# Two-layer block with convolution, mLSTM and attention branches and gated FFN

A Trainium2 kernel in Tile, and a series of changes to it. Each change is traced through the code, then its result is given.

Two layers run over 512 tokens and 256 context columns; each layer mixes a convolution, an mLSTM and an attention branch and then applies a gated FFN in groups of hidden blocks. `Weights.take` streams weight blocks in the order of `plan`, and ScalarE and GpSimd split each into a high and a low part, which `proj` multiplies in three matmuls per block and column segment. SBUF tiles come from tagged families with fixed slot counts, such as `t3` with 3, `AC` with 4, `P` with 4 and `C` with 8, and matmul results land in three PSUM families of two slots each. The modulation vectors in `mods` are produced by the generators `ada` and `ada_dve`, which wait in `pending` and advance one `yield` per `background` step. The framework derives semaphores and slot releases from the order in which the code issues reads and writes, so a value must be issued before its reader.

## The inputs

The reference program's inputs, by name, type and shape:

~~~text
x: float32 [1, 512, 1024]
c: float32 [1, 1024]
ctx: float32 [1, 256, 1024]
c_ctx: float32 [1024]
ada_w: float32 [2, 1024, 6144]
ada_b: float32 [2, 6144]
norm1_w: float32 [2, 1024]
norm2_w: float32 [2, 1024]
w_in: float32 [2, 1024, 8976]
branch_gate_b: float32 [2, 3072]
conv_dw_w: float32 [2, 31, 512]
conv_dw_b: float32 [2, 512]
conv_ln_w: float32 [2, 512]
conv_ln_b: float32 [2, 512]
w_conv_out: float32 [2, 512, 1024]
mlstm_gate_b: float32 [2, 16]
mlstm_norm_w: float32 [2, 1024]
w_mlstm_out: float32 [2, 1024, 1024]
q_norm_w: float32 [2, 64]
k_norm_w: float32 [2, 64]
w_attn_out: float32 [2, 512, 1024]
w_out: float32 [2, 1024, 1024]
ffn_w_up: float32 [2, 1024, 5632]
ffn_conv_w: float32 [2, 3, 5632]
ffn_conv_b: float32 [2, 5632]
ffn_w_down: float32 [2, 2816, 1024]
~~~

## The kernel

This version passes the check below. Parts that the changes do not touch are left out, as marked.

~~~python
from contextlib import ExitStack
import numpy as np
import concourse.bass as bass
import concourse.tile as tile
from concourse import mybir
F32 = mybir.dt.float32
F32R = mybir.dt.float32r
I32 = mybir.dt.int32
AF = mybir.ActivationFunctionType
ALU = mybir.AluOpType
AX = mybir.AxisListType
PSUM = bass.MemoryType.PSUM
DRAM = bass.MemoryType.DRAM
D = 1024
KC = D // 128
L = 512
C = 256
T = L + C
DEPTH = 2
EPS = 1e-6
CONV = 512
TAPS = 31
HALF = TAPS // 2
NH = 4
HD = 256
AH = 8
DFF = 2816
NF = DFF // 128
GRID_W = 64
GP = HALF + L + HALF + C + HALF
CW = L + HALF + C
XO, CO = HALF, HALF + L + HALF
NEG = -1e30
O_CONV, O_Q, O_K, O_V, O_O = 0, 1024, 2048, 3072, 4096
O_G, O_AQ, O_AK, O_AV, O_BG = 5120, 5136, 5648, 5776, 5904
FGROUPS = [4, 4, 4, 4, 2, 4]
SKEW = 1
UNIT = 8
SUB = 4
HEAD_MIX = "g0 c g1 o0 g2 o1 q y n v"
LAST_MIX = "g0 o0 g1 o1 g2 b x0 x1 s y b n s"
OUT_MIX = {5: "k b", 7: "a b"}
GATES = [(w, m) for w in (1, 0, 2) for m in range(KC)]
AT_Q = (0, 3)
def span(a, n=128):
    return tuple(range(a, a + n))
def ffn_order():
    out, waiting, i = [], None, 0
    for n in FGROUPS:
        for j in range(n):
            if j == min(SKEW, n - 1) and waiting:
                out.append(waiting)
                waiting = None
            out.append(("up", i + j, 1))
        if waiting:
            out.append(waiting)
        waiting = ("down", i, n)
        i += n
    return out + [waiting]
def plan():
    out = []
    def cols8(m, cols, ks=range(KC)):
        for k in ks:
            out.append((m, k * 128, cols))
    def qk(h):
        for base in (O_Q, O_K):
            for j in range(2):
                cols8("w_in", span(base + h * HD + j * 128))
    def val(h):
        for k in range(KC):
            for j in range(2):
                out.append(("w_in", k * 128, span(O_V + h * HD + j * 128)))
    def conv(i):
        cols8("w_in", span(O_CONV + i * 128))
        cols8("w_in", span(O_CONV + CONV + i * 128))
# ... lines 76 to 85 left out
    def query(c):
        cols8("w_in", span(O_AQ + c * 64, 64) + span(O_AQ + (c + 4) * 64, 64))
    gates = iter(GATES)
    def gate_of():
        g = next(gates, None)
        if g:
            cols8("w_in", span(O_BG + g[0] * D + g[1] * 128))
    def conv_out(m):
        cols8("w_conv_out", span(m * 128), range(4))
# ... lines 95 to 131 left out
    for kind, a, n in ffn_order():
        if kind == "up":
            cols8("ffn_w_up", span(a * 128))
            cols8("ffn_w_up", span(DFF + a * 128))
            continue
        for _ in range(2 if a + n == NF else 1):
            for m in range(KC):
                for i in range(a, a + n):
                    out.append(("ffn_w_down", i * 128, span(m * 128)))
    return out
PARS = dict(n1=(0, 8), adab=(8, 48), n2=(56, 8), cb=(64, 4), gb=(68, 1), qw=(69, 1), kw=(70, 1), fw0=(71, 66), fb0=(137, 22),
            bg=(159, 24), cw=(183, 124), lnw=(307, 4), lnb=(311, 4), mnw=(315, 8), fw1=(323, 66), fb1=(389, 22))
NPAR, NPRE, NHALF = 411, 56, 159
def layout(inp):
    f = {k: np.asarray(v) for k, v in inp.items()}
    x, ctx = f["x"][0], f["ctx"][0]
    arr = {}
    arr["xt"] = np.ascontiguousarray(np.concatenate([x, ctx], 0).T.reshape(KC, 128, T))
    cc = np.zeros((128, KC, 2), np.float32)
    cc[:, :, 0] = f["c"][0].reshape(KC, 128).T
    cc[:, :, 1] = f["c_ctx"].reshape(KC, 128).T
    arr["cc"] = cc
    blocks = plan()
    nu = len(blocks) // UNIT
    ws = np.zeros((DEPTH, nu, 128, UNIT, 128), np.float32)
    for l in range(DEPTH):
        for b, (m, r, cols) in enumerate(blocks):
            w = f[m][l]
            if m == "w_attn_out":
                rows = list(range(r * 64, r * 64 + 64)) + list(range((r + 4) * 64, (r + 4) * 64 + 64))
                blk = w[rows][:, list(cols)]
            elif cols[0] + 127 == cols[-1]:
                blk = w[r:r + 128, cols[0]:cols[0] + 128]
            else:
                blk = np.zeros((128, 128), np.float32)
# ... lines 167 to 173 left out
    par = np.zeros((DEPTH, 128, NPAR), np.float32)
    def put(l, name, a):
        o, n = PARS[name]
        par[l, :, o:o + n] = a
    for l in range(DEPTH):
        cols = lambda v: v.reshape(-1, 128).T
        put(l, "n1", cols(f["norm1_w"][l]))
        put(l, "n2", cols(f["norm2_w"][l]))
        put(l, "adab", cols(f["ada_b"][l]))
        put(l, "bg", cols(f["branch_gate_b"][l]))
        put(l, "cw", f["conv_dw_w"][l].reshape(TAPS, 4, 128).transpose(2, 1, 0).reshape(128, 124))
        put(l, "cb", cols(f["conv_dw_b"][l]))
        put(l, "lnw", cols(f["conv_ln_w"][l]))
        put(l, "lnb", cols(f["conv_ln_b"][l]))
        g = f["mlstm_gate_b"][l]
        gb = np.zeros((128, 1), np.float32)
        for i, p in ((0, 0), (1, 64), (2, 32), (3, 96)):
            gb[p:p + 4, 0] = g[4 * i:4 * i + 4]
        put(l, "gb", gb)
        put(l, "mnw", cols(f["mlstm_norm_w"][l]))
        put(l, "qw", np.concatenate([f["q_norm_w"][l]] * 2)[:, None])
        put(l, "kw", np.concatenate([f["k_norm_w"][l]] * 2)[:, None])
        fw, fb = f["ffn_conv_w"][l].reshape(3, 2 * NF, 128).transpose(2, 1, 0), cols(f["ffn_conv_b"][l])
        for i in range(2):
            put(l, f"fw{i}", fw[:, i * NF:i * NF + NF].reshape(128, 66))
            put(l, f"fb{i}", fb[:, i * NF:i * NF + NF])
    arr["par"] = par
    i128 = np.eye(128, dtype=np.float32)
    bd = np.kron(np.eye(2), np.ones((64, 1))).astype(np.float32)
    t, s = np.meshgrid(np.arange(128), np.arange(128))
    mf = np.where(t >= s, 0.0, NEG).astype(np.float32)
    mb = np.where(t <= s, 0.0, NEG).astype(np.float32)
# ... lines 206 to 216 left out
    col = np.tile(np.arange(GRID_W, dtype=np.float32), L // GRID_W)
    ang = np.concatenate([row[:, None] * inv, col[:, None] * inv], 1).astype(np.float32)
    cos, sin = np.cos(ang).T, np.sin(ang).T
    arr["rope"] = np.stack([np.concatenate([cos] * 4, 0), np.concatenate([sin, -sin] * 2, 0)], 1).astype(np.float32)
    return arr
NSEL = 3 * 128 + 3
HURRY = 3000
IDLE = -4000
SOON = 500
class Weights:
    def __init__(self, tc, dram, l, pool, blocks):
        self.tc, self.nc, self.dram, self.l, self.pool = tc, tc.nc, dram, l, pool
        self.blocks, self.pos = blocks, 0
    def take(self, n):
        nc = self.nc
        out = []
        for _ in range(n):
            b = self.pos
            with self.tc.high_priority(offset=HURRY if self.l or b >= RAW * UNIT else 0):
                if b % UNIT == 0:
                    self.raw = self.pool.tile([128, UNIT * 128], F32, tag="raw", bufs=RAW, name=f"raw{self.l}_{b}")
                    nc.sync.dma_start(out=self.raw, in_=self.dram[self.l, b // UNIT].rearrange("p u m -> p (u m)"))
                if b % SUB == 0:
                    o = (b % UNIT) * 128
                    src = self.raw[:, o:o + SUB * 128]
                    self.hi = self.pool.tile([128, SUB * 128], F32R, tag="wh", name=f"wh{self.l}_{b}")
                    self.lo = self.pool.tile([128, SUB * 128], F32R, tag="wl", name=f"wl{self.l}_{b}")
                    nc.scalar.activation(out=self.hi, in_=src, func=AF.Copy)
                    nc.gpsimd.tensor_tensor(out=self.lo, in0=src, in1=self.hi.bitcast(F32), op=ALU.subtract)
            out.append((self.hi, self.lo, (b % SUB) * 128))
            self.pos += 1
        return out
RAW = 3
def build(tc, A, dbg=None):
# ... lines 251 to 253 left out
    with ExitStack() as es:
        cp = es.enter_context(tc.tile_pool(name="cst", bufs=1))
        xp = es.enter_context(tc.tile_pool(name="xp", bufs=8))
        wp = es.enter_context(tc.tile_pool(name="wp", bufs=3))
        tp = es.enter_context(tc.tile_pool(name="tp", bufs=1))
        dp = es.enter_context(tc.tile_pool(name="dp", bufs=1, space=DRAM))
        pp = es.enter_context(tc.tile_pool(name="pp", bufs=2, space=PSUM))
        uid = [0]
        def nm(s):
            uid[0] += 1
            return f"{s}_{uid[0]}"
        def alloc(tag, bufs, w, dt=F32):
            return tp.tile([128, w], dt, tag=tag, name=nm(tag), bufs=bufs)
        def big():
            return xp.tile([128, T], F32, tag="big", name=nm("big"))
        def t3(w=T):
            return alloc("t3", 3, w)
        def sg2():
            return alloc("sig", 2, T)
        def tb(dt=F32, w=T):
            return alloc("B", 8, w, dt)
        def tcc(dt=F32, w=T):
            return alloc("C", 8, w, dt)
        def tac(w, dt=F32):
            return alloc("AC", 4, w, dt)
        def tgl(w, dt=F32):
            return alloc("G", 2, w, dt)
        def mm():
            return pp.tile([128, 1024], F32, tag="mm", name=nm("mm"))
        def sm(w=512):
            return pp.tile([128, w], F32, tag="sm", name=nm("sm"))
        def pv(w=512):
            return pp.tile([128, w], F32, tag="pv", name=nm("pv"))
        def debug(name, ap):
            if dbg is not None and name in dbg:
                sp.dma_start(out=A["dbg_" + name], in_=ap)
        def copy(out, in_):
            act.activation(out=out, in_=in_, func=AF.Copy)
        def gated(out, v, t):
            dve.scalar_tensor_tensor(out=out, in0=t, scalar=1.0, in1=v, op0=ALU.add, op1=ALU.mult)
        def lo_part(out, src, hi, eng=None):
            (eng or dve).tensor_tensor(out=out, in0=src, in1=hi.bitcast(F32), op=ALU.subtract)
        cc = cp.tile([128, KC, 2], F32, name="cc")
        sp.dma_start(out=cc, in_=A["cc"])
        cst = cp.tile([128, NSEL + 16], F32, name="cst")
# ... lines 299 to 304 left out
        for l in range(DEPTH):
            p_ = cp.tile([128, NPRE], F32, name=f"pre{l}")
            sp.dma_start(out=p_, in_=A["par"][l, :, 0:NPRE])
            pre.append(p_)
        cs = cp.tile([128, KC, 32], F32, name="cs")
        dve.memset(cs, 0.0)
        unit = cp.tile([128, 33], F32, name="unit")
        pool.memset(unit, 0.0)
        pool.memset(unit[:, 1:2], 1.0)
        csg = cp.tile([128, KC, 2], F32, name="csg")
        act.activation(out=csg, in_=cc, func=AF.Sigmoid)
        dve.tensor_tensor(out=cs[:, :, 0:2], in0=csg, in1=cc, op=ALU.mult)
        eps = cp.tile([128, 1], F32, name="eps")
        dve.memset(eps, EPS)
        def layer_pars(l):
            p_ = tp.tile([128, NPAR - NPRE], F32, tag="par", name=nm("par"), bufs=1)
            sp.dma_start(out=p_, in_=A["par"][l, :, NPRE:NPAR])
            pars.append(p_)
            a_ = p_[:, NHALF - NPRE:]
            pool.tensor_scalar(out=a_, in0=a_, scalar1=0.5, scalar2=None, op0=ALU.mult)
        mods = [cp.tile([128, 48, 2], F32, name=f"mod{l}") for l in range(DEPTH)]
        def par(l, name, i=0, n=1):
            o = PARS[name][0] + i
            return pre[l][:, o:o + n] if o < NPRE else pars[l][:, o - NPRE:o - NPRE + n]
        def ada(l, vec, first=False):
            acc = pv()
            for k in range(KC):
                if first:
                    rs = [tb(w=512), tcc(w=512)]
                    for i in range(2):
                        sp.dma_start(out=rs[i], in_=A["aw"][l, vec, k, :, 512 * i:512 * i + 512])
                    cols = [rs[g // 2][:, (g % 2) * 256:(g % 2) * 256 + 256] for g in range(4)]
                else:
                    r = wp.tile([128, 1024], F32, tag="raw", bufs=RAW, name=nm("ada"))
                    sp.dma_start(out=r, in_=A["aw"][l, vec, k])
                    cols = [r[:, g * 256:g * 256 + 256] for g in range(4)]
                for g in range(4):
                    pe.matmul(acc[32 * g:32 * g + 32, 0:256], cs[:, k, :], cols[g],
                              start=(k == 0), stop=(k == KC - 1), tile_position=(0, 32 * g))
                yield
            ada_end(l, vec, acc)
            yield
        def ada_end(l, vec, acc):
            tr = sm()
            for j in range(2):
                row = alloc("rd", RD, 128)
                act.activation(out=row, in_=acc[:, 128 * j:128 * j + 128], func=AF.Copy)
                pe.matmul(tr[:, 8 * j:8 * j + 8], row, sel, start=True, stop=True)
            dve.tensor_tensor(
                out=mods[l][:, vec * 8:vec * 8 + 8, :].rearrange("p (g j) s -> p g j s", g=4),
                in0=tr[:, 0:16].rearrange("p (j g s) -> p g j s", j=2, g=4),
                in1=par(l, "adab", vec * 8, 8).rearrange("p (g j o) -> p g j o", g=4, o=1).to_broadcast([128, 4, 2, 2]),
                op=ALU.add)
        def ada_dve(l, vec, streams=2):
            accs = [[alloc("P", PB, 512) for _ in range(2)] for _ in range(streams)]
            for k in range(KC):
                r = wp.tile([128, 1024], F32, tag="raw", bufs=RAW, name=nm("ada"))
                sp.dma_start(out=r, in_=A["aw"][l, vec, k])
                for q in range(streams):
                    for j in range(2):
                        r_, a_ = r[:, 512 * j:512 * j + 512], accs[q][j]
                        if k == 0:
                            dve.tensor_scalar(out=a_, in0=r_, scalar1=cs[:, k, q:q + 1], scalar2=None, op0=ALU.mult)
                        else:
                            dve.scalar_tensor_tensor(out=a_, in0=r_, scalar=cs[:, k, q:q + 1], in1=a_, op0=ALU.mult, op1=ALU.add)
                    yield
            acc = pv()
            for q in range(streams):
                for g in range(4):
                    pe.matmul(acc[32 * g:32 * g + 32, 0:256], unit[:, 1 - q:33 - q],
                              accs[q][g // 2][:, (g % 2) * 256:(g % 2) * 256 + 256],
                              start=(q == 0), stop=(q == streams - 1), tile_position=(0, 32 * g))
            ada_end(l, vec, acc)
            yield
        pending = []
        def background(n=1):
            for _ in range(n):
                while pending:
                    try:
                        next(pending[0])
                        break
                    except StopIteration:
                        pending.pop(0)
        def background_all():
            while pending:
                background()
        X, XC = (0, L, 0), (L, C, 1)
        XA, XB = (0, L // 2, 0), (L // 2, L // 2, 0)
        def ones_sum(src, a, n):
            ps = sm()
            for i, s_ in enumerate(src):
                pe.matmul(ps[:, 0:n], one.to_broadcast([128, 128]), s_[:, a:a + n], start=(i == 0),
                          stop=(i == len(src) - 1))
            return ps
        def spread(src, w, row=0):
            r = sm()
            for g in range(4):
                pe.matmul(r[:, g * w:g * w + w], ident[:, 32 * g + row:32 * g + row + 1].to_broadcast([128, 128]), src[:, 0:w],
                          start=True, stop=True)
            return r
        def row_sums(srcs, a, w):
            ps = sm()
            for i, s_ in enumerate(srcs):
                for g in range(4):
                    pe.matmul(ps[32 * g:32 * g + 32, 0:w], one.to_broadcast([128, 32]), s_[:, a + g * w:a + g * w + w],
                              start=(i == 0), stop=(i == len(srcs) - 1), tile_position=(0, 32 * g))
            return ps
        def rsqrt(sums, scale, room, newton):
            y, v, a, b = room
            if not newton:
# ... lines 415 to 429 left out
        def rstd(srcs, a, n, cnt, newton):
            w = n // 4
            ps = row_sums(srcs, a, w)
            s_ = srcs[-1]
            return spread(rsqrt(ps[:, 0:w], 1.0 / cnt, [s_[:, a + i * w:a + i * w + w] for i in range(4)], newton), w)
# ... lines 435 to 452 left out
        class Norm:
            def __init__(self, l, nw, sc0, sh0):
                self.l, self.sc0, self.sh0, self.nw = l, sc0, sh0, nw
                self.acc = alloc("rs", 2, T)
                self.last = {}
                self.amul = None
                self.hs = []
            def square(self, k, x, seg):
                o, n, s = seg
                if k == 0:
                    act.activation(out=self.acc[:, o:o + n], in_=x[:, o:o + n], func=AF.Square)
                    return
                q = t3()
                act.activation(out=q[:, o:o + n], in_=x[:, o:o + n], func=AF.Square)
                if k < KC - 1:
                    dve.tensor_tensor(out=self.acc[:, o:o + n], in0=self.acc[:, o:o + n], in1=q[:, o:o + n], op=ALU.add)
                else:
                    self.last[seg] = q
            def scale_early(self, xs, seg):
                o, n, s = seg
                r = rstd([self.acc, self.last[seg]], o, n, D, NEWTON[0])[:, 0:n]
                for k in range(KC):
                    dve.tensor_tensor(out=xs[k][:, o:o + n], in0=xs[k][:, o:o + n], in1=r, op=ALU.mult)
            def apply(self, xs, seg, scaled=False):
                o, n, s = seg
                l = self.l
                if self.amul is None:
                    self.amul = tp.tile([128, KC, 2], F32, tag="amul", name=nm("amul"), bufs=2)
                    for q in range(2):
                        dve.scalar_tensor_tensor(out=self.amul[:, :, q], in0=mods[l][:, self.sc0:self.sc0 + KC, q],
                                                 scalar=1.0, in1=par(l, self.nw, 0, KC), op0=ALU.add, op1=ALU.mult)
                    for k in range(KC):
                        self.hs.append((xp.tile([128, T], F32R, tag="hh", name=nm("hh")),
                                        xp.tile([128, T], F32R, tag="hl", name=nm("hl"))))
                if not scaled:
                    r = rstd([self.acc, self.last[seg]], o, n, D, NEWTON[0])[:, 0:n]
                for k in range(KC):
                    hh, hl = self.hs[k]
                    y = t3()[:, o:o + n]
                    if not scaled:
                        dve.tensor_tensor(out=y, in0=xs[k][:, o:o + n], in1=r, op=ALU.mult)
                    act.activation(out=y, in_=xs[k][:, o:o + n] if scaled else y, func=AF.Identity,
                                   scale=self.amul[:, k, s:s + 1], bias=mods[l][:, self.sh0 + k, s:s + 1])
                    if k in DVE_HI:
                        dve.tensor_copy(hh[:, o:o + n], y)
                    else:
                        copy(hh[:, o:o + n], y)
                    lo_part(hl[:, o:o + n], y, hh[:, o:o + n], dve if k in DVE_LO else pool)
        def proj(wts, hs, sts, segs=None):
            ps = mm()
            n_k = len(wts)
            for o, n, s in sts:
                so = o if segs is None else segs[s]
                for k, ((wh, wl, j), (hh, hl)) in enumerate(zip(wts, hs)):
                    for i, (w_, h_) in enumerate(((wh, hh), (wh, hl), (wl, hh))):
                        first = k == 0 and i == 0 and o % 512 == 0
                        pe.matmul(ps[:, o:o + n], w_[:, j:j + 128], h_[:, so:so + n], start=first,
                                  stop=(k == n_k - 1 and i == 2), skip_group_check=True)
            return ps
        def split(src, w, make, eng=None):
            hi, lo = make(), make()
            copy(hi[:, 0:w], src)
            lo_part(lo[:, 0:w], src, hi[:, 0:w], eng)
            return hi, lo
        xscr = dp.tile([KC, 128, T], F32, name="xscr")
# ... lines 518 to 532 left out
        for l in range(DEPTH):
# ... lines 534 to 537 left out
            W = Weights(tc, A["ws"], l, wp, blocks)
            hs = norm.hs
            def qk_proj(h):
                parts = []
                for which in range(2):
                    w, sts = (tq, own) if which == 0 else (T, both)
                    for j in range(2):
                        ps = proj(W.take(KC), hs, sts)
                        parts.append(split(ps[:, 0:w], w, lambda: tb(F32R)))
                        background()
                return parts[0:2], parts[2:4]
            gp = proj(W.take(KC), hs, both)
            if l == 0:
                pending += [ada(0, i) for i in (2, 4, 3, 5) if i not in ADA_LATE]
            q, k = qk_proj(0)
            with tc.high_priority(offset=SOON):
                gb = par(l, "gb")
                def rows(back):
                    out = []
                    for (no, n), so in (((0, L), C), ((L, C), 0)):
                        nat = slice(no, no + n)
                        if back:
                            nat = slice(no + n - 1, no - 1 if no else None, -1)
                        out.append((nat, slice(so, so + n)))
                    return out
                dirs = [(slice(0, 32), nat, sc) for nat, sc in rows(False)]
                dirs += [(slice(32, 36), nat, sc) for nat, sc in rows(True)]
                R = slice(0, 36)
                li, z, e, u, ln, lf, ms, g = [tcc() for _ in range(8)]
                for P_, nat, sc in dirs:
                    act.activation(out=li[P_, sc], in_=gp[P_, nat], func=AF.Identity, bias=gb[P_])
                act.activation(out=z[R, :], in_=gp[64:100, 0:T], func=AF.Identity, bias=gb[64:100])
                act.activation(out=e[R, :], in_=z[R, :], func=AF.Abs)
                act.activation(out=e[R, :], in_=e[R, :], func=AF.Exp, scale=-1.0)
                dve.tensor_scalar(out=u[R, :], in0=e[R, :], scalar1=1.0, scalar2=None, op0=ALU.add)
                act.activation(out=ln[R, :], in_=u[R, :], func=AF.Ln)
# ... lines 574 to 590 left out
                rdram = dp.tile([36, T], F32, name=f"rows{l}")
                act.dma_start(out=rdram, in_=rr[R, :])
                emt = tp.tile([128, T // 256, 128], F32, tag="emt", name=nm("emt"))
# ... lines 594 to 599 left out
                NB = T // 128
# ... lines 601 to 621 left out
                bias = tp.tile([128, 8, 21], F32, tag="bias", name=nm("bias"))
# ... lines 623 to 632 left out
                def scan_block(nat, dr):
                    if dr == 0:
                        return nat - 4 if nat >= 4 else nat + 2
                    return 5 - nat
                def bcol(dr, h, key, query):
                    j, b = scan_block(key, dr), scan_block(query, dr)
                    c_ = j if j == b else 6 + offs[b - j] + j
                    return bias[:, dr * 4 + h, c_:c_ + 1]
# ... lines 641 to 779 left out
            def apply_v(parts, v):
                vh, vl = v
                ps = pv()
                for ki, (key, p_) in enumerate(parts):
                    ph, pl = p_[:, 0:256], p_[:, 256:512]
                    for dd in range(2):
                        vo = (key % 3) * 256 + dd * 128
                        for i, (v_, b_) in enumerate(((vh, ph), (vh, pl), (vl, ph))):
                            pe.matmul(ps[:, dd * 256:dd * 256 + 256], v_[key // 3][:, vo:vo + 128], b_,
                                      start=(ki == 0 and i == 0 and dd == 0), stop=(ki == len(parts) - 1 and i == 2),
                                      skip_group_check=True)
                return ps
            def o_gate(j):
                ps = proj(W.take(KC), hs, own)
                t = alloc("rs", 2, T)
                act.activation(out=t[:, 0:tq], in_=ps[:, 0:tq], func=AF.Tanh, scale=0.5)
                return t
            gates, sgs = iter(GATES), []
            def bgate():
                g = next(gates, None)
                if g is None:
                    return
                ps = proj(W.take(KC), hs, own)
                t = sg2()
                act.activation(out=t[:, 0:tq], in_=ps[:, 0:tq], func=AF.Tanh, scale=0.5, bias=par(l, "bg", g[0] * 8 + g[1]))
                sgs.append(t)
# ... lines 806 to 826 left out
            def chunk(c_):
                t = tgl(T) if c_ < 2 else tb() if c_ == 2 else alloc("rs", 2, T)
                ocs.append(qk_norm(proj(W.take(KC), hs, own), own, par(l, "qw"), t, c_ > 1))
# ... lines 830 to 835 left out
                def value(grp, parts):
                    ps = apply_v(parts, v)
                    o = grp[0] * 128
                    for dd in range(2):
                        copy(ht[dd][:, o:o + 256], ps[:, dd * 256:dd * 256 + 256])
# ... lines 841 to 887 left out
            mg = []
            csegs = [(o, 0 if s == 0 else L + HALF, n) for o, n, s in own]
            s01, q01 = alloc("rs", 2, T), alloc("rs", 2, T)
            for o, a, n in csegs:
                for i in range(1, 4):
                    dve.tensor_tensor(out=s01[:, o:o + n], in0=s01[:, o:o + n] if i > 1 else cacc[0][:, a:a + n],
                                      in1=cacc[i][:, a:a + n], op=ALU.add)
                mps = ones_sum([s01], o, n)
                for i in range(4):
                    dve.scalar_tensor_tensor(out=cacc[i][:, a:a + n], in0=mps[:, 0:n], scalar=-1.0 / CONV,
                                             in1=cacc[i][:, a:a + n], op0=ALU.mult, op1=ALU.add)
                for i in range(4):
                    t = q01 if i == 0 else t3()
                    act.activation(out=t[:, o:o + n], in_=cacc[i][:, a:a + n], func=AF.Square)
                    if i:
                        dve.tensor_tensor(out=q01[:, o:o + n], in0=q01[:, o:o + n], in1=t[:, o:o + n], op=ALU.add)
                r_ = rstd([q01], o, n, CONV, NEWTON[2])
                for i in range(4):
                    dve.tensor_tensor(out=cacc[i][:, a:a + n], in0=cacc[i][:, a:a + n], in1=r_[:, 0:n], op=ALU.mult)
            if l == 0:
                pending += [ada_dve(0, i) for i in ADA_LATE]
            for m in range(KC):
                ps = proj(W.take(KC), ogs, own)
                background(OBG if m >= OB0 else 0)
                t = big()
                gated(t[:, 0:tq], ps[:, 0:tq], sgs[m][:, 0:tq])
                mg.append(t)
                for step in OUT_MIX.get(m, "b").split():
                    if step[0] == "x":
                        chunk(int(step[1]))
                    elif step == "k":
                        kn = qk_norm(proj(W.take(KC), hs, both), both, par(l, "kw"), t3())
                    elif step == "a":
                        avp = proj(W.take(KC), hs, both)
                        av = t3()
                        copy(av, avp[:, 0:T])
                    elif step == "b":
                        bgate()
# ... lines 926 to 929 left out
            for v_ in range(2):
                own_, oth = slice(64 * v_, 64 * v_ + 64), slice(64 - 64 * v_, 128 - 64 * v_)
                a = tb(F32R)
                copy(a[own_, :], kn[own_, :])
# ... lines 934 to 941 left out
            vt = [tb(F32R).rearrange("p (b n) -> p b n", n=192) for _ in range(3)]
            for i, (lo_, hi_, val) in enumerate(((0, 4, 1.0), (0, 2, 1.0), (2, 4, 0.0), (0, 4, 0.0))):
                t = vt[(0, 1, 1, 2)[i]]
                pool.memset(t[:, lo_:hi_, 64:128].bitcast(F32), val)
            def vblock(b, low):
                i = 6 * low + b
                return vt[i // 4][:, i % 4, :]
            for i in range(3):
# ... lines 950 to 952 left out
                    pe.matmul(tps[:, b * 128:b * 128 + 128], av[:, c0:c0 + 128], ident, start=True, stop=True)
                src = tps[:, 0:256].rearrange("p (b v x) -> p b v x", b=2, v=2)
                bh, bl = [vt[j // 4][:, j % 4:j % 4 + 2, :].rearrange("p b (g x) -> p b g x", x=64)[:, :, 0:3:2, :]
                          for j in (2 * i, 6 + 2 * i)]
                copy(bh, src)
                lo_part(bl, src, bh)
            def branch_out(m, src, sg):
                ps = proj(W.take(4), src, own)
                t = t3()
                gated(t[:, 0:tq], ps[:, 0:tq], sg[:, 0:tq])
                pool.tensor_tensor(out=mg[m][:, 0:tq], in0=mg[m][:, 0:tq], in1=t[:, 0:tq], op=ALU.add)
            def queries(qn, v_):
                own_, oth = slice(64 * v_, 64 * v_ + 64), slice(64 - 64 * v_, 128 - 64 * v_)
                o0 = 64 - 64 * v_
                q1, q2 = tcc(F32R), tcc(F32R)
                copy(q1[own_, 0:tq], qn[own_, 0:tq])
                copy(q1[oth, 0:tq], qn[own_, 0:tq])
                pool.memset(q2[oth, 0:tq].bitcast(F32), 0.0)
                lo_part(q2[own_, 0:tq], qn[own_, 0:tq], q1[own_, 0:tq])
                return q1, q2
            def maxima(q1, q2, v_):
                o0 = 64 - 64 * v_
                mx = tp.tile([128, 8], F32, tag="mx", name=nm("mx"), bufs=2)
# ... lines 976 to 991 left out
            def attend(q1, q2, v_, oc):
                own_, oth = slice(64 * v_, 64 * v_ + 64), slice(64 - 64 * v_, 128 - 64 * v_)
                for qo, n_q, s in own:
                    ops = pv()
                    kb = list(range(NB)) if s == 0 else [4, 5]
                    for ki, b in enumerate(kb):
                        ksl = slice(b * 128, b * 128 + 128)
                        ps = sm()
                        pe.matmul(ps[:, 0:n_q], ks_[v_][:, ksl], q1[:, qo:qo + n_q], start=True, stop=False)
                        pe.matmul(ps[:, 0:n_q], kr[v_][:, ksl], q2[:, qo:qo + n_q], start=False, stop=True)
                        ph, pl = alloc("P", PB, 512, F32R), alloc("P", PB, 512, F32R)
                        if ki in EXP2:
                            act.activation(out=ph[:, 0:n_q], in_=ps[:, 0:n_q], func=AF.Exp, scale=0.125)
                        p_ = t3()
                        act.activation(out=p_[:, 0:n_q], in_=ps[:, 0:n_q], func=AF.Exp, scale=0.125)
                        if ki not in EXP2:
                            dve.tensor_copy(ph[:, 0:n_q], p_[:, 0:n_q])
                        lo_part(pl[:, 0:n_q], p_[:, 0:n_q], ph[:, 0:n_q], pool if ki % 2 else dve)
                        for i, (a_, b_) in enumerate(((0, ph), (0, pl), (1, ph))):
                            pe.matmul(ops[:, 0:n_q], vblock(b, a_)[:, 64 * v_:64 * v_ + 128], b_[:, 0:n_q],
                                      start=(ki == 0 and i == 0), stop=(ki == len(kb) - 1 and i == 2))
                        yield
                    rc, w = alloc("den", 1, 512), n_q // 2
                    for i, to in enumerate((oth, own_)):
                        copy(rc[to, 0:w], ops[oth, i * w:i * w + w])
                    dve.reciprocal(rc[:, 0:w], rc[:, 0:w])
                    for i, at in enumerate((oth, own_)):
                        dve.tensor_tensor(out=oc[own_, qo + i * w:qo + i * w + w], in0=ops[own_, i * w:i * w + w],
                                          in1=rc[at, 0:w], op=ALU.mult)
            def head(i):
                heads.append(queries(ocs[i // 2], i % 2))
                yield
                yield from maxima(*heads[i], i % 2)
            ao = []
            def merge_in(oc):
                hi, lo = tac(T, F32R), tcc(F32R)
                copy(hi[:, 0:tq], oc[:, 0:tq])
                lo_part(lo[:, 0:tq], oc[:, 0:tq], hi[:, 0:tq])
                ao.append((hi, lo))
            for _ in head(0):
                pass
            ys = []
            for i in range(4):
                sg, zz = t3(), t3()
                for o, a, n in csegs:
                    src = cacc[i][:, a:a + n]
                    act.activation(out=sg[:, o:o + n], in_=src, func=AF.Tanh, scale=par(l, "lnw", i), bias=par(l, "lnb", i))
                    dve.tensor_scalar(out=zz[:, o:o + n], in0=src, scalar1=par(l, "lnw", i), scalar2=par(l, "lnb", i),
                                      op0=ALU.mult, op1=ALU.add)
                gated(zz[:, 0:tq], zz[:, 0:tq], sg[:, 0:tq])
                hi, lo = tac(T, F32R), tcc(F32R)
                copy(hi[:, 0:tq], zz[:, 0:tq])
                lo_part(lo[:, 0:tq], zz[:, 0:tq], hi[:, 0:tq])
                ys.append((hi, lo))
            for i in range(AH):
                nxt = head(i + 1) if i + 1 < AH else iter(())
                for ki, _ in enumerate(attend(*heads[i], i % 2, ocs[i // 2])):
                    if ki in PREP:
                        next(nxt, None)
                    if ki == (BR_AT if i < AH - 1 else LAST):
                        with tc.high_priority(offset=FILL):
                            branch_out(i, ys, sgs[i + KC])
                    if ki == (BG_AT if i < AH - 1 else LAST):
                        with tc.high_priority(offset=FILL):
                            bgate()
                    if ki == (Q_AT if i < AH - 1 else LAST):
                        if i in AT_Q:
                            chunk(AT_Q.index(i) + 2)
# ... lines 1060 to 1085 left out
            def residual(ps, m, seg, gain):
                o, n, s = seg
                dve.scalar_tensor_tensor(out=xs[m][:, o:o + n], in0=ps[:, o:o + n], scalar=mods[l][:, gain + m, s:s + 1],
                                         in1=xs[m][:, o:o + n], op0=ALU.mult, op1=ALU.add)
            half = tp.tile([128, KC, 2], F32, tag="amul", name=nm("half"), bufs=2)
            dve.tensor_scalar(out=half, in0=mods[l][:, 16:24, :], scalar1=0.5, scalar2=None, op0=ALU.mult)
            for seg in segs:
                for m in range(KC):
                    ps = proj(W.take(KC), ms_, [(seg[0] if wc else 0, seg[1], seg[2])], None if wc else (seg[0], 0))
                    o, n, s = seg
                    po = o if wc else 0
                    dve.scalar_tensor_tensor(out=xs[m][:, o:o + n], in0=ps[:, po:po + n],
                                             scalar=half[:, m, s:s + 1], in1=xs[m][:, o:o + n], op0=ALU.mult,
                                             op1=ALU.add)
                    norm.square(m, xs[m], seg)
                    if seg == segs[1] and m == AT_APPLY:
                        norm.apply(xs, segs[0])
            if l == 0:
                debug("x1", xs[2])
            norm.apply(xs, segs[1])
            hs = norm.hs
            if l + 1 < DEPTH:
                pending += [ada_dve(l + 1, i, 1 if i > 1 else 2) for i in (1, 0, 2, 4, 3, 5)]
            us = {}
            for kind, i0, n_g in ffn_order():
                if kind == "up":
                    uc = []
                    for half in range(2):
                        fw, fb = (lambda j: par(l, f"fw{half}", 3 * i0 + j)), par(l, f"fb{half}", i0)
                        ps = proj(W.take(KC), hs, own if i0 or wc else segs)
                        t = tac(T)
                        act.activation(out=t[:, 0:tq], in_=ps[:, 0:tq], func=AF.Identity, scale=fw(1), bias=fb)
                        for o, n, s in own:
                            dve.scalar_tensor_tensor(out=t[:, o + 1:o + n], in0=ps[:, o:o + n - 1],
                                                     scalar=fw(0), in1=t[:, o + 1:o + n],
                                                     op0=ALU.mult, op1=ALU.add)
                            dve.scalar_tensor_tensor(out=t[:, o:o + n - 1], in0=ps[:, o + 1:o + n],
                                                     scalar=fw(2), in1=t[:, o:o + n - 1],
                                                     op0=ALU.mult, op1=ALU.add)
                        uc.append(t)
                        background()
                    sg = t3()
                    act.activation(out=sg[:, 0:tq], in_=uc[1][:, 0:tq], func=AF.Tanh)
                    gated(sg[:, 0:tq], uc[1][:, 0:tq], sg[:, 0:tq])
                    dve.tensor_tensor(out=sg[:, 0:tq], in0=sg[:, 0:tq], in1=uc[0][:, 0:tq], op=ALU.mult)
                    hi, lo = tb(F32R), tcc(F32R)
                    copy(hi[:, 0:tq], sg[:, 0:tq])
                    lo_part(lo[:, 0:tq], sg[:, 0:tq], hi[:, 0:tq])
                    us[i0] = hi, lo
                    continue
                ug = [us.pop(i) for i in range(i0, i0 + n_g)]
                if i0 + n_g < NF:
                    for m in range(KC):
                        ps = proj(W.take(n_g), ug, own)
                        for seg in own:
                            residual(ps, m, seg, 40)
                        if m % DBG == DBG - 1:
                            background()
                    continue
                background_all()
                if l == DEPTH - 1:
                    for m in range(KC):
                        ps = proj(W.take(n_g), ug, own)
                        residual(ps, m, X, 40)
                        sp.dma_start(out=A["out"][m], in_=xs[m][:, 0:L])
                else:
                    norm = Norm(l + 1, "n1", 8, 0)
                    for seg in segs:
                        for m in range(KC):
# ... lines 1155 to 1162 left out
            if l + 1 < DEPTH:
                norm.apply(xs, segs[1])
            assert W.pos in (len(blocks), len(blocks) - 8 * FGROUPS[-1])
PB = 4
EARLY = 0
NEWTON = (0, 0, 0, 0)
FILL, BR_AT, BG_AT, Q_AT = -50, 0, 0, 0
PREP = (0, 2, 3, 5)
DBG = 1
OBG = 8
OB0 = 1
ADA_LATE = ()
DVE_HI, DVE_LO = range(8), (0, 2, 4, 6)
AT_APPLY = 1
LAST = 5
EXP2 = range(8)
RD = 2
def kernel(**inputs):
    import concourse.bacc as bacc
    from concourse.bass_utils import run_bass_kernel_spmd
    arrays = layout(inputs)
    nc = bacc.Bacc("TRN2", target_bir_lowering=False, num_devices=1)
    A = {k: nc.dram_tensor(k, v.shape, mybir.dt.from_np(v.dtype), kind="ExternalInput").ap() for k, v in arrays.items()}
    A["out"] = nc.dram_tensor("out", (KC, 128, L), F32, kind="ExternalOutput").ap()
    with tile.TileContext(nc, schedule_with_timeline_sim=True) as tc:
        build(tc, A)
    r = run_bass_kernel_spmd(nc, [arrays], core_ids=[0])
    got = r.results[0]["out"]
    return np.ascontiguousarray(got.reshape(D, L).T).reshape(1, L, D)
~~~

## The check

Each version is built for the chip and then run in the instruction-level simulator with its race detector on. The run must end, and the outputs must be finite and agree with the reference within bounds. A version can fail by a data race (a PSUM bank conflict among them), a semaphore race, a deadlock, NaN or inf, wrong values, a read of memory that it has not written, or a refusal by the build. The simulator fills memory that was never written with NaN and refuses most reads of bytes that still belong to an earlier tile. Tile gives a tile its slot at its first write; tiles of one tag take their slots in the order in which the code first writes them, while other ready work may be reordered; a deadlock over slots is found when the kernel is built.

## Change 1, to the kernel above

This one passes the check and is taken as given; some later changes start from it.

~~~diff
--- before.py
+++ after.py
@@ -39,7 +39,7 @@
 SUB = 4
 HEAD_MIX = "g0 c g1 o0 g2 o1 q y n v"
 LAST_MIX = "g0 o0 g1 o1 g2 b x0 x1 s y b n s"
-OUT_MIX = {5: "k b", 7: "a b"}
+OUT_MIX = {5: "b k", 6: "b a"}
 GATES = [(w, m) for w in (1, 0, 2) for m in range(KC)]
 AT_Q = (0, 3)
 def span(a, n=128):
@@ -547,8 +547,6 @@
                         background()
                 return parts[0:2], parts[2:4]
             gp = proj(W.take(KC), hs, both)
-            if l == 0:
-                pending += [ada(0, i) for i in (2, 4, 3, 5) if i not in ADA_LATE]
             q, k = qk_proj(0)
             with tc.high_priority(offset=SOON):
                 gb = par(l, "gb")
@@ -905,10 +903,10 @@
                 for i in range(4):
                     dve.tensor_tensor(out=cacc[i][:, a:a + n], in0=cacc[i][:, a:a + n], in1=r_[:, 0:n], op=ALU.mult)
             if l == 0:
-                pending += [ada_dve(0, i) for i in ADA_LATE]
+                pending += [ada_dve(0, i) for i in (2, 4, 3, 5)]
             for m in range(KC):
                 ps = proj(W.take(KC), ogs, own)
-                background(OBG if m >= OB0 else 0)
+                background(OBG)
                 t = big()
                 gated(t[:, 0:tq], ps[:, 0:tq], sgs[m][:, 0:tq])
                 mg.append(t)
@@ -956,6 +954,19 @@
                           for j in (2 * i, 6 + 2 * i)]
                 copy(bh, src)
                 lo_part(bl, src, bh)
+            ys = []
+            for i in range(4):
+                sg, zz = t3(), t3()
+                for o, a, n in csegs:
+                    src = cacc[i][:, a:a + n]
+                    act.activation(out=sg[:, o:o + n], in_=src, func=AF.Tanh, scale=par(l, "lnw", i), bias=par(l, "lnb", i))
+                    dve.tensor_scalar(out=zz[:, o:o + n], in0=src, scalar1=par(l, "lnw", i), scalar2=par(l, "lnb", i),
+                                      op0=ALU.mult, op1=ALU.add)
+                gated(zz[:, 0:tq], zz[:, 0:tq], sg[:, 0:tq])
+                hi, lo = tac(T, F32R), tcc(F32R)
+                copy(hi[:, 0:tq], zz[:, 0:tq])
+                lo_part(lo[:, 0:tq], zz[:, 0:tq], hi[:, 0:tq])
+                ys.append((hi, lo))
             def branch_out(m, src, sg):
                 ps = proj(W.take(4), src, own)
                 t = t3()
@@ -1011,13 +1022,9 @@
                             pe.matmul(ops[:, 0:n_q], vblock(b, a_)[:, 64 * v_:64 * v_ + 128], b_[:, 0:n_q],
                                       start=(ki == 0 and i == 0), stop=(ki == len(kb) - 1 and i == 2))
                         yield
-                    rc, w = alloc("den", 1, 512), n_q // 2
-                    for i, to in enumerate((oth, own_)):
-                        copy(rc[to, 0:w], ops[oth, i * w:i * w + w])
-                    dve.reciprocal(rc[:, 0:w], rc[:, 0:w])
-                    for i, at in enumerate((oth, own_)):
-                        dve.tensor_tensor(out=oc[own_, qo + i * w:qo + i * w + w], in0=ops[own_, i * w:i * w + w],
-                                          in1=rc[at, 0:w], op=ALU.mult)
+                    rc = alloc("den", 1, 512)
+                    dve.reciprocal(rc[own_, 0:n_q], ops[oth, 0:n_q])
+                    dve.tensor_tensor(out=oc[own_, qo:qo + n_q], in0=ops[own_, 0:n_q], in1=rc[own_, 0:n_q], op=ALU.mult)
             def head(i):
                 heads.append(queries(ocs[i // 2], i % 2))
                 yield
@@ -1030,19 +1037,6 @@
                 ao.append((hi, lo))
             for _ in head(0):
                 pass
-            ys = []
-            for i in range(4):
-                sg, zz = t3(), t3()
-                for o, a, n in csegs:
-                    src = cacc[i][:, a:a + n]
-                    act.activation(out=sg[:, o:o + n], in_=src, func=AF.Tanh, scale=par(l, "lnw", i), bias=par(l, "lnb", i))
-                    dve.tensor_scalar(out=zz[:, o:o + n], in0=src, scalar1=par(l, "lnw", i), scalar2=par(l, "lnb", i),
-                                      op0=ALU.mult, op1=ALU.add)
-                gated(zz[:, 0:tq], zz[:, 0:tq], sg[:, 0:tq])
-                hi, lo = tac(T, F32R), tcc(F32R)
-                copy(hi[:, 0:tq], zz[:, 0:tq])
-                lo_part(lo[:, 0:tq], zz[:, 0:tq], hi[:, 0:tq])
-                ys.append((hi, lo))
             for i in range(AH):
                 nxt = head(i + 1) if i + 1 < AH else iter(())
                 for ki, _ in enumerate(attend(*heads[i], i % 2, ocs[i // 2])):
@@ -1170,11 +1164,9 @@
 PREP = (0, 2, 3, 5)
 DBG = 1
 OBG = 8
-OB0 = 1
-ADA_LATE = ()
 DVE_HI, DVE_LO = range(8), (0, 2, 4, 6)
 AT_APPLY = 1
-LAST = 5
+LAST = 4
 EXP2 = range(8)
 RD = 2
 def kernel(**inputs):
~~~

## Change 2, on top of change 1

This one passes the check and is taken as given; some later changes start from it.

~~~diff
--- before.py
+++ after.py
@@ -139,9 +139,9 @@
                 for i in range(a, a + n):
                     out.append(("ffn_w_down", i * 128, span(m * 128)))
     return out
-PARS = dict(n1=(0, 8), adab=(8, 48), n2=(56, 8), cb=(64, 4), gb=(68, 1), qw=(69, 1), kw=(70, 1), fw0=(71, 66), fb0=(137, 22),
-            bg=(159, 24), cw=(183, 124), lnw=(307, 4), lnb=(311, 4), mnw=(315, 8), fw1=(323, 66), fb1=(389, 22))
-NPAR, NPRE, NHALF = 411, 56, 159
+PARS = dict(n1=(0, 8), adab=(8, 48), n2=(56, 8), bg=(64, 24), cw=(88, 124), cb=(212, 4), lnw=(216, 4), lnb=(220, 4),
+            gb=(224, 1), mnw=(225, 8), qw=(233, 1), kw=(234, 1), fw=(235, 132), fb=(367, 44))
+NPAR, NPRE = 411, 56
 def layout(inp):
     f = {k: np.asarray(v) for k, v in inp.items()}
     x, ctx = f["x"][0], f["ctx"][0]
@@ -193,10 +193,8 @@
         put(l, "mnw", cols(f["mlstm_norm_w"][l]))
         put(l, "qw", np.concatenate([f["q_norm_w"][l]] * 2)[:, None])
         put(l, "kw", np.concatenate([f["k_norm_w"][l]] * 2)[:, None])
-        fw, fb = f["ffn_conv_w"][l].reshape(3, 2 * NF, 128).transpose(2, 1, 0), cols(f["ffn_conv_b"][l])
-        for i in range(2):
-            put(l, f"fw{i}", fw[:, i * NF:i * NF + NF].reshape(128, 66))
-            put(l, f"fb{i}", fb[:, i * NF:i * NF + NF])
+        put(l, "fw", f["ffn_conv_w"][l].reshape(3, 2 * NF, 128).transpose(2, 1, 0).reshape(128, 132))
+        put(l, "fb", cols(f["ffn_conv_b"][l]))
     arr["par"] = par
     i128 = np.eye(128, dtype=np.float32)
     bd = np.kron(np.eye(2), np.ones((64, 1))).astype(np.float32)
@@ -320,8 +318,10 @@
             p_ = tp.tile([128, NPAR - NPRE], F32, tag="par", name=nm("par"), bufs=1)
             sp.dma_start(out=p_, in_=A["par"][l, :, NPRE:NPAR])
             pars.append(p_)
-            a_ = p_[:, NHALF - NPRE:]
-            pool.tensor_scalar(out=a_, in0=a_, scalar1=0.5, scalar2=None, op0=ALU.mult)
+            for name, i, n in (("bg", 0, 24), ("cw", 0, 124), ("lnw", 0, 4), ("lnb", 0, 4), ("mnw", 0, 8), ("fw", 66, 66),
+                               ("fb", 22, 22)):
+                a_ = par(l, name, i, n)
+                pool.tensor_scalar(out=a_, in0=a_, scalar1=0.5, scalar2=None, op0=ALU.mult)
         mods = [cp.tile([128, 48, 2], F32, name=f"mod{l}") for l in range(DEPTH)]
         def par(l, name, i=0, n=1):
             o = PARS[name][0] + i
@@ -547,6 +547,8 @@
                         background()
                 return parts[0:2], parts[2:4]
             gp = proj(W.take(KC), hs, both)
+            if l == 0:
+                pending += [ada(0, 2), ada(0, 4), ada(0, 3)] + ([] if A5 else [ada(0, 5)])
             q, k = qk_proj(0)
             with tc.high_priority(offset=SOON):
                 gb = par(l, "gb")
@@ -902,11 +904,8 @@
                 r_ = rstd([q01], o, n, CONV, NEWTON[2])
                 for i in range(4):
                     dve.tensor_tensor(out=cacc[i][:, a:a + n], in0=cacc[i][:, a:a + n], in1=r_[:, 0:n], op=ALU.mult)
-            if l == 0:
-                pending += [ada_dve(0, i) for i in (2, 4, 3, 5)]
             for m in range(KC):
                 ps = proj(W.take(KC), ogs, own)
-                background(OBG)
                 t = big()
                 gated(t[:, 0:tq], ps[:, 0:tq], sgs[m][:, 0:tq])
                 mg.append(t)
@@ -1105,16 +1104,17 @@
                 if kind == "up":
                     uc = []
                     for half in range(2):
-                        fw, fb = (lambda j: par(l, f"fw{half}", 3 * i0 + j)), par(l, f"fb{half}", i0)
+                        f = half * NF + i0
                         ps = proj(W.take(KC), hs, own if i0 or wc else segs)
                         t = tac(T)
-                        act.activation(out=t[:, 0:tq], in_=ps[:, 0:tq], func=AF.Identity, scale=fw(1), bias=fb)
+                        act.activation(out=t[:, 0:tq], in_=ps[:, 0:tq], func=AF.Identity, scale=par(l, "fw", 3 * f + 1),
+                                       bias=par(l, "fb", f))
                         for o, n, s in own:
                             dve.scalar_tensor_tensor(out=t[:, o + 1:o + n], in0=ps[:, o:o + n - 1],
-                                                     scalar=fw(0), in1=t[:, o + 1:o + n],
+                                                     scalar=par(l, "fw", 3 * f), in1=t[:, o + 1:o + n],
                                                      op0=ALU.mult, op1=ALU.add)
                             dve.scalar_tensor_tensor(out=t[:, o:o + n - 1], in0=ps[:, o + 1:o + n],
-                                                     scalar=fw(2), in1=t[:, o:o + n - 1],
+                                                     scalar=par(l, "fw", 3 * f + 2), in1=t[:, o:o + n - 1],
                                                      op0=ALU.mult, op1=ALU.add)
                         uc.append(t)
                         background()
@@ -1160,10 +1160,10 @@
 PB = 4
 EARLY = 0
 NEWTON = (0, 0, 0, 0)
-FILL, BR_AT, BG_AT, Q_AT = -50, 0, 0, 0
+FILL, BR_AT, BG_AT, Q_AT = 0, 0, 0, 0
 PREP = (0, 2, 3, 5)
+A5 = 0
 DBG = 1
-OBG = 8
 DVE_HI, DVE_LO = range(8), (0, 2, 4, 6)
 AT_APPLY = 1
 LAST = 4
~~~

## Change 3, on top of change 1

~~~diff
--- before.py
+++ after.py
@@ -1022,9 +1022,13 @@
                             pe.matmul(ops[:, 0:n_q], vblock(b, a_)[:, 64 * v_:64 * v_ + 128], b_[:, 0:n_q],
                                       start=(ki == 0 and i == 0), stop=(ki == len(kb) - 1 and i == 2))
                         yield
-                    rc = alloc("den", 1, 512)
-                    dve.reciprocal(rc[own_, 0:n_q], ops[oth, 0:n_q])
-                    dve.tensor_tensor(out=oc[own_, qo:qo + n_q], in0=ops[own_, 0:n_q], in1=rc[own_, 0:n_q], op=ALU.mult)
+                    rc, w = alloc("den", 1, 512), n_q // 2
+                    for i, to in enumerate((oth, own_)):
+                        copy(rc[to, 0:w], ops[oth, i * w:i * w + w])
+                    dve.reciprocal(rc[:, 0:w], rc[:, 0:w])
+                    for i, at in enumerate((oth, own_)):
+                        dve.tensor_tensor(out=oc[own_, qo + i * w:qo + i * w + w], in0=ops[own_, i * w:i * w + w],
+                                          in1=rc[at, 0:w], op=ALU.mult)
             def head(i):
                 heads.append(queries(ocs[i // 2], i % 2))
                 yield
~~~

The change splits the softmax division into two column halves, copying denominators into both partition halves of `rc` before one reciprocal over all partitions. Two things are to be checked: whether each half of `ops[own_]` is multiplied by the `rc[at]` rows that hold its own columns' reciprocals, and whether the single `den` slot is released by one segment's multiplies before the next `rc` is written.

`vblock(b, a_)[:, 64 * v_:64 * v_ + 128]` sets 64 value columns beside the 64 filled columns, so `ops[own_]` holds numerators and every row of `ops[oth]` the denominators. `w` is 256 for 512 queries and 128 for 256. The copies put the denominators of columns 0 to `w` - 1 into `rc[oth, 0:w]` and those of `w` to 2`w` - 1 into `rc[own_, 0:w]`. These 64 + 64 rows are all that `dve.reciprocal(rc[:, 0:w], rc[:, 0:w])` reads.

The multiplies walk `(oth, own_)` in the same order, so each column half meets its own reciprocals. Each has one PSUM and one SBUF input, within the limit of one PSUM tensor input that the Trainium skill's PSUM page gives VectorE.

`alloc("den", 1, 512)` gives one slot, and an `rc` has five accessors: two copies, the reciprocal and two multiplies. They need only this segment's `ops` and this `rc`, and the multiplies write `oc`; none needs a later `rc`. The next segment's first `copy` is issued after them and waits for their release, so the slot passes on without a circle.

Verdict: it passes the check.

Result: the version passed the check.

## Change 4, to the kernel above

~~~diff
--- before.py
+++ after.py
@@ -547,8 +547,6 @@
                         background()
                 return parts[0:2], parts[2:4]
             gp = proj(W.take(KC), hs, both)
-            if l == 0:
-                pending += [ada(0, i) for i in (2, 4, 3, 5) if i not in ADA_LATE]
             q, k = qk_proj(0)
             with tc.high_priority(offset=SOON):
                 gb = par(l, "gb")
~~~

The change removes the statement that queues `ada(0, i)` in `pending` after the first projection of layer 0, leaving `ADA_LATE` empty. Two things are to be checked: whether vectors 2, 3, 4 and 5 of `mods[0]` are written before `half`, `norm.apply` and `residual` read them, and whether the `background` calls in layer 0 remain valid with what `pending` then holds.

Two statements share out layer 0's vectors 2, 4, 3 and 5: the removed one queued those `not in ADA_LATE`, and `pending += [ada_dve(0, i) for i in ADA_LATE]` queues the others. `ADA_LATE = ()`, so the removed statement carried all four and the surviving one adds an empty list. Both generators end in `ada_end`, which writes `mods[l][:, vec * 8:vec * 8 + 8, :]`. Columns 16 to 47 of `mods[0]` thus lose their writer.

After the attention branch, `dve.tensor_scalar(out=half, in0=mods[l][:, 16:24, :], ...)` reads vector 2. With no write issued there is nothing to wait for, and the instruction takes bytes of the `mod0` tile that nothing filled. `norm.apply` and `residual` with gain 40 would read further unwritten columns, but they are issued later.

The `background` calls stay valid: with an empty list `while pending:` falls through. The FFN then queues only `ada_dve(l + 1, ...)`, which writes `mods[1]`. A chip would scale the residual by whatever the SBUF held.

Verdict: it reads memory that it has not written, or goes out of bounds.

Result: the version read memory that it had not written, or went out of bounds.

~~~text
RuntimeError: Attempt to read data for sbuf tensor mod0_90 (id: 14) accessed memory that's uninitialized
~~~

## Change 5, on top of change 2

~~~diff
--- before.py
+++ after.py
@@ -367,7 +367,7 @@
                             dve.tensor_scalar(out=a_, in0=r_, scalar1=cs[:, k, q:q + 1], scalar2=None, op0=ALU.mult)
                         else:
                             dve.scalar_tensor_tensor(out=a_, in0=r_, scalar=cs[:, k, q:q + 1], in1=a_, op0=ALU.mult, op1=ALU.add)
-                    yield
+                yield
             acc = pv()
             for q in range(streams):
                 for g in range(4):
@@ -1098,6 +1098,7 @@
             norm.apply(xs, segs[1])
             hs = norm.hs
             if l + 1 < DEPTH:
+                pending += [ada_dve(l, 5)] if A5 else []
                 pending += [ada_dve(l + 1, i, 1 if i > 1 else 2) for i in (1, 0, 2, 4, 3, 5)]
             us = {}
             for kind, i0, n_g in ffn_order():
@@ -1133,7 +1134,7 @@
                         ps = proj(W.take(n_g), ug, own)
                         for seg in own:
                             residual(ps, m, seg, 40)
-                        if m % DBG == DBG - 1:
+                        if m % 2:
                             background()
                     continue
                 background_all()
@@ -1162,8 +1163,7 @@
 NEWTON = (0, 0, 0, 0)
 FILL, BR_AT, BG_AT, Q_AT = 0, 0, 0, 0
 PREP = (0, 2, 3, 5)
-A5 = 0
-DBG = 1
+A5 = 1
 DVE_HI, DVE_LO = range(8), (0, 2, 4, 6)
 AT_APPLY = 1
 LAST = 4
~~~

The change moves layer 0's vector 5 to an `ada_dve` queued before the FFN, yields once per `k`, and calls `background` at odd `m` in the down loops. Two things are to be checked: whether the `background` calls before the first down group carry that generator through `ada_end`, and whether all layer 1 vectors are in `mods[1]` before `norm.apply` reads them.

`yield` now stands in the `k` loop, so `ada_dve(0, 5)` has 8 yields plus the one after `ada_end`: 9 steps. Ahead of it the layer loop queues in `pending` only the generators for vectors 2, 4 and 3. The version it starts from passes and reads all three by `norm.apply(xs, segs[1])`, and no earlier `background` call changes, so their `ada_end` calls have been issued by then. A finished generator is popped inside a call and costs no step.

In `ffn_order`, `min(SKEW, n - 1)` is 1, so the first `("down", 0, 4)` follows `up` 0 to 4. Five `up` entries with two halves make 10 `background` calls. The ninth runs the eight `unit` matmuls and `ada_end`, which writes columns 40 to 47 before `residual(ps, m, seg, 40)` reads any.

Layer 1 adds six generators of 9 steps, 63 in all with vector 5. The 22 `up` entries give 44 calls, and five down groups with four odd `m` give 20, together 64. `background_all()` then empties whatever is left in `pending` before the last group, and the layer's `norm.apply` on `mods[1]` is issued after it.

Verdict: it passes the check.

Result: the version passed the check.

## Change 6, on top of change 2

~~~diff
--- before.py
+++ after.py
@@ -1098,6 +1098,7 @@
             norm.apply(xs, segs[1])
             hs = norm.hs
             if l + 1 < DEPTH:
+                pending += [ada_dve(l, 5)] if A5 else []
                 pending += [ada_dve(l + 1, i, 1 if i > 1 else 2) for i in (1, 0, 2, 4, 3, 5)]
             us = {}
             for kind, i0, n_g in ffn_order():
@@ -1162,7 +1163,7 @@
 NEWTON = (0, 0, 0, 0)
 FILL, BR_AT, BG_AT, Q_AT = 0, 0, 0, 0
 PREP = (0, 2, 3, 5)
-A5 = 0
+A5 = 1
 DBG = 1
 DVE_HI, DVE_LO = range(8), (0, 2, 4, 6)
 AT_APPLY = 1
~~~

The change sets `A5` to 1, so layer 0's vector 5 is computed by an `ada_dve` queued before the FFN instead of by `ada` near the layer's start. Two things are to be checked: whether the `background` calls before the first down group carry that generator through `ada_end`, and whether its four `P` tiles are released before the next `ada_dve` writes its own.

The inner `yield` of `ada_dve` stands in `for q in range(streams)`, and `streams` is 2. Eight `k` values give 16 yields, and one more follows `ada_end`, so vector 5 needs 17 steps. `A5 = 1` also drops `ada(0, 5)` from the start of the layer, which leaves this generator to write `mods[0][:, 40:48, :]`.

`ffn_order` puts `("down", 0, 4)` after `up` 0 to 4, since `min(SKEW, n - 1)` is 1. Five `up` entries with two halves make 10 `background` calls, so at most 10 of the 17 steps are issued. The down loop then calls `residual(ps, m, seg, 40)` for `m` = 0 ahead of its own `background()`. It reads column 40, for which no write has been issued, so nothing orders it behind `ada_end`. The read finds bytes never written; a chip would use a stale gain.

The `P` slots are not at fault. The four tiles of `accs` fill `PB` = 4, their last readers are the `unit` matmuls of step 17, and `background` starts the next generator only after that.

Verdict: it reads memory that it has not written, or goes out of bounds.

Result: the version read memory that it had not written, or went out of bounds.

~~~text
RuntimeError: Attempt to read data for sbuf tensor mod0_90 (id: 14) accessed memory that's uninitialized
~~~
